# A change to a kernel

A Trainium2 kernel in raw Bass. Each change is traced through the code before it is run; then its result is given, and at the end why.

## The inputs

From the reference program:

~~~python
D_MODEL = 1024
BATCH = 1
SEQ = 256
DEPTH = 2
GRID_W = 64
CTX_LEN = 256
HEAD_DIM = 64
ROPE_THETA = 10000.0
NORM_EPS = 1e-6
NEG_INF = -1e30
SWA_HEADS = 8
SWA_KV_HEADS = 2
WINDOW = 128
BLOCK = 128
RWKV_HEADS = 8
RWKV_WIDTH = RWKV_HEADS * HEAD_DIM
DECAY_LORA = 64
AAA_LORA = 64
GATE_LORA = 128
RWKV_GN_EPS = 64e-5
DIFF_HEADS = 4
DIFF_V_DIM = 2 * HEAD_DIM
DIFF_SUBLN_EPS = 1e-5
N_BRANCHES = 3
D_FF = 2816
N_EXPERTS = 8
TOP_K = 2
D_FF_EXPERT = 3584
MOE_BLOCK = 128
N_DENSE = (DEPTH + 1) // 2
N_MOE = DEPTH // 2
SWA_Q = SWA_HEADS * HEAD_DIM
SWA_KV = SWA_KV_HEADS * HEAD_DIM
RWKV_SPLITS = (RWKV_WIDTH, RWKV_WIDTH, RWKV_WIDTH, DECAY_LORA, DECAY_LORA, AAA_LORA, AAA_LORA, GATE_LORA)
RWKV_COLS = 3 * RWKV_WIDTH + 2 * DECAY_LORA + 2 * AAA_LORA + GATE_LORA
DIFF_QK = DIFF_HEADS * 2 * HEAD_DIM
DIFF_V = DIFF_HEADS * DIFF_V_DIM
IN_SPLITS = (SWA_Q, SWA_KV, SWA_KV, RWKV_COLS, DIFF_QK, DIFF_QK, DIFF_V, N_BRANCHES * D_MODEL)
~~~

The reference program's inputs, by name, type and shape:

~~~text
x: float32 [1, 256, 1024]
c: float32 [1, 1024]
ctx: float32 [1, 256, 1024]
c_ctx: float32 [1024]
ada_w: float32 [2, 1024, 6144]
ada_b: float32 [2, 6144]
pre_mix_g: float32 [2, 1024]
post_mix_g: float32 [2, 1024]
pre_ffn_g: float32 [2, 1024]
post_ffn_g: float32 [2, 1024]
w_in: float32 [2, 1024, 7296]
swa_sink: float32 [2, 8]
rwkv_mu_prev: float32 [2, 1920]
rwkv_mu_next: float32 [2, 1920]
rwkv_w0: float32 [2, 2, 512]
rwkv_w_up: float32 [2, 2, 64, 512]
rwkv_a0: float32 [2, 2, 512]
rwkv_a_up: float32 [2, 2, 64, 512]
rwkv_g_up: float32 [2, 128, 512]
rwkv_k_k: float32 [2, 512]
rwkv_k_a: float32 [2, 512]
rwkv_r_k: float32 [2, 8, 64]
rwkv_lnx_g: float32 [2, 512]
rwkv_lnx_b: float32 [2, 512]
diff_lambda: float32 [2, 4, 64]
diff_subln_g: float32 [2, 128]
proj_swa: float32 [2, 512, 1024]
proj_rwkv: float32 [2, 512, 1024]
proj_diff: float32 [2, 512, 1024]
w_out: float32 [2, 1024, 1024]
ffn_w_gate: float32 [1, 1024, 2816]
ffn_w_up: float32 [1, 1024, 2816]
ffn_w_down: float32 [1, 2816, 1024]
router_w: float32 [1, 1024, 8]
moe_w_gate: float32 [1, 8, 1024, 3584]
moe_w_up: float32 [1, 8, 1024, 3584]
moe_w_down: float32 [1, 8, 3584, 1024]
~~~

## The kernel

This version passes the check below. Parts that the changes do not touch are left out, as marked.

~~~python
import math
from contextlib import ExitStack
import numpy as np
import concourse.bass as bass
from concourse import mybir
D = 1024
T = 512
SEQ = 256
KT = D // 128
HD = 64
CH = 64
NCH = T // CH
FF = 2816
FT = FF // 128
EF = 3584
# ... lines 16 to 21 left out
RT_TILES = RW_COLS // 128
KAPPA = math.exp(-0.5)
BWD = [3, 2, 1, 0, 7, 6, 5, 4]
# ... lines 25 to 50 left out
    eye = np.eye(128, dtype=f)
    blk = np.kron(np.eye(2), np.full((64, 64), 1 / 64)).astype(f)
# ... lines 53 to 64 left out
    stacked = np.concatenate([masks[0] * low, incl, np.ones((128, 2, 64), f)], 2).reshape(128, -1)
# ... lines 66 to 83 left out
        self.banks, self.full, self.free = banks, full, free
# ... lines 85 to 87 left out
    def start(self, name):
        self.starts[name] = self.made
    def begin(self, name):
        self.taken = self.starts[name]
    def claim(self):
        self.due = max(0, self.made - len(self.banks) + 1)
        return self.banks[self.made % len(self.banks)]
    def done(self, name=None):
        self.made += 1
        self.jobs[name] = self.made
    def take(self):
        self.taken += 1
        return self.banks[(self.taken - 1) % len(self.banks)]
# ... lines 101 to 106 left out
        for n, parts in enumerate(chunks):
# ... lines 108 to 111 left out
    def landed(self):
        return self.sems[self.arrived % len(self.sems)], self.in_count[self.arrived]
    def arrive(self):
        self.arrived += 1
        return self.slots[(self.arrived - 1) % len(self.slots)]
    def release(self, ring):
        self.released.append((ring.full, ring.made))
class Halved:
    def __init__(self, sem, name, K, reuse, copies, raw, weight_sum, half, token_sum, tokens_ready=None):
        self.K, self.reuse, self.copies = K, reuse, copies
        self.raw, self.weight_sum, self.half, self.token_sum = raw, weight_sum, half, token_sum
        self.done, self.copied = sem(name + "_half_products"), sem(name + "_halves_copied")
# ... lines 124 to 132 left out
    def __call__(self, sem, k=1):
        self.n[sem.name] = self.n.get(sem.name, 0) + k
        return self.n[sem.name]
def trunk(nc, io, out):
# ... lines 137 to 142 left out
    with ctx:
        def sb(name, shape, dt=f32):
            return ctx.enter_context(nc.sbuf_tensor(name, shape, dt))
        def sem(name):
            return ctx.enter_context(nc.semaphore(name))
        HT = sb("HT", [128, KT, T])
        AT = sb("AT", [128, KT, T])
        SLOTS, SLOT = 3, 4096
        WR = sb("WR", [128, SLOTS, SLOT])
        YA = sb("YA", [128, 4, T])
        YB = sb("YB", [128, 4, T])
        YC = sb("YC", [128, 4, T])
# ... lines 155 to 160 left out
        muc = sb("muc", [128, RT_TILES])
        cvec = sb("cvec", [128, 32])
        sink8, cv2, cv1, cv3 = cvec[:, 8:16], cvec[:, 16:20], cvec[:, 24:28], cvec[:, 28:32]
        RS = sb("RS", [128, 2, T])
# ... lines 165 to 173 left out
        ar = sb("ar", [128, AR_W])
        def V(l, name, i=None):
            a, w = VEC[name]
            a += l * VEC_L
            return vec[:, a:a + w] if i is None else vec[:, a + i:a + i + 1]
# ... lines 179 to 181 left out
        eye, swap, blk, ones = tb("eye"), tb("swap"), tb("blk"), tb("ones")
        masks = tb("masks").rearrange("p (m d c) -> p m d c", m=8, d=2)
        stacked = tb("stacked").rearrange("p (d c) -> p d c", d=2)
        def area(at, n, w=T):
            return ar[:, at:at + n * w].rearrange("p (n w) -> p n w", n=n)
        Rr, Rk, Rv, Rkk = area(0, 4), area(2048, 4), area(4096, 4), area(6144, 4)
        Ra = ar[:, 8192:12288].rearrange("p (d j t) -> p d j t", d=2, j=4)
        CW = CH + 1
        Rc = ar[:, 12288:12288 + 2 * 4 * NCH * CW].rearrange("p (d j c w) -> p d j c w", d=2, j=4, c=NCH)
        TR0 = 12288 + 2 * 4 * NCH * CW
        HTf = HT[:, :, :].rearrange("p k t -> p (k t)")
        tail = [ar[:, TR0 + i * 512:TR0 + i * 512 + 512] for i in range(8)]
        Sst, bonus_tmp = tail[0], tail[7]
        key_rate = tail[1].rearrange("p (d q w) -> p d q w", d=2, q=4)
        BK = [ar[:, TR0 + 1024:TR0 + 2048].rearrange("p (q w) -> p q w", q=8),
              RS[:, :, :].rearrange("p i t -> p (i t)").rearrange("p (q w) -> p q w", q=8)]
        E1, E2, E3 = tail[6], tail[4], tail[5]
        MV = HTf[:, 0:3072].rearrange("p (b n w) -> p b n w", b=2, n=3)
        LT = HTf[:, 3072:3584]
        CC = ar[:, TR0 + 8 * 512:TR0 + 8 * 512 + 8 * CW].rearrange("p (q w) -> p q w", q=8)
        assert TR0 + 8 * 512 + 8 * CW <= AR_W
        tmpO = [HTf[:, 0:512], HTf[:, 512:1024]]
        thw, wdin, adin, gdin, sgd = tail[0:5]
        thw1, adin1 = HTf[:, 1536:2048], HTf[:, 2048:2560]
# ... lines 206 to 211 stand in the diff
        Kd = area(5120, 4)
        Vt = area(7168, 4, 640)
# ... lines 214 to 238 left out
        CAP, NB = 96, 3
        WIDE = (512, 384)
# ... lines 241 to 275 left out
        A = Ring(banks[0:3], sem("a_full"), sem("a_free"))
        V_ = Ring(banks[3:6], sem("v_full"), sem("v_free"))
        S = Ring(banks[6:8], sem("s_full"), sem("s_free"))
# ... lines 279 to 354 left out
        to_pe_a = sem("act_to_pe")
        to_pe_v = sem("vector_to_pe")
        to_act = sem("vector_to_act")
        lam_in, lam_out = sem("exponent_ready"), sem("exponential_ready")
# ... lines 359 to 365 stand in the diff
        centred, decayed = sem("chunk_centred"), sem("chunk_decayed")
        operands_ready, responses_ready = sem("chunk_operands_ready"), sem("chunk_responses_ready")
        pairs_ready, state_ready = sem("turned_pairs_ready"), sem("state_ready")
        turned_ready = sem("inverse_turned")
        bonus_ready = sem("bonus_ready")
# ... lines 371 to 383 left out
        for l in range(2):
# ... lines 385 to 422 left out
            else:
                for e in range(NE):
                    for s_ in range(2):
                        cols = slice(0, 4 * WIDE[0]) if s_ == 0 else slice(4 * WIDE[0], EF)
# ... lines 427 to 429 left out
                    for s_ in range(2):
                        n = WIDE[s_]
                        rows = io["moe_w_down"][0, e, 4 * WIDE[0] * s_:4 * WIDE[0] * s_ + 4 * n, :]
# ... lines 433 to 439 left out
        W = Stream(chunks, w_in, [WR[:, i, :] for i in range(SLOTS)])
        last = [WR[:, (len(chunks) - i) % SLOTS, :] for i in (3, 2, 1)]
# ... lines 442 to 445 left out
        landed, arrive, release = W.landed, W.arrive, W.release
        def lent_tiles(l):
            x, x2 = [WR[:, i, :] for i in lent[l]]
# ... lines 449 to 455 left out
        C0s = (0, SEQ)
# ... lines 457 to 468 left out
        def by_direction(x, i, width, first=0, count=CH):
# ... lines 470 to 475 stand in the diff
            return engine.tensor_tensor(CC.rearrange("p (d j) w -> p d j w", d=2), by_direction(rows, i, CW, 0, CW),
                                        middle.to_broadcast([128, 2, 4, CW]), ALU.subtract)
        marks = {}
# ... lines 479 to 482 left out
        def _(pe):
            seen = Seen()
            pe.wait_ge(vectors_in, 16)
            def mm(o, lhsT, rhs, first, last):
                return pe.matmul(o, lhsT, rhs, start=first, stop=last)
            def ada_product(l, j, ring=S):
                first = l == 0 and j < 4
                if first:
                    pe.wait_ge(*E.landed())
                    w = E.arrive().rearrange("p (k n) -> p k n", k=KT)
                else:
                    pe.wait_ge(*landed())
                    w = arrive().rearrange("p (k n) -> p k n", k=KT)
                bank = ring.claim()
                pe.wait_ge(ring.free, ring.due)
                for k in range(KT):
                    cols = w[:, k, :].rearrange("p (i g c) -> p g i c", g=4, c=32)
# ... lines 500 to 518 left out
            def squares_summed(name, c0, src, order):
# ... lines 520 to 522 left out
                pe.wait_ge(V_.free, V_.due)
# ... lines 524 to 529 left out
            def pair_summed(name, c0, k0, squares, products, squared, logits=False):
                bank = V_.claim()
                if k0 == 0:
                    pe.wait_ge(sw_ready, seen(sw_ready))
                    pe.wait_ge(V_.free, V_.due)
# ... lines 535 to 580 left out
            def spread(name, c0, i=0):
                pe.wait_ge(diag_ready, seen(diag_ready))
                bank = S.claim()
                pe.wait_ge(S.free, S.due)
# ... lines 585 to 630 left out
            def feature_major(w, n_tiles, c0, ring, tag, src=None, first=False, beside=None):
                for i in range(n_tiles):
                    bank = ring.claim()
                    pe.wait_ge(ring.free, ring.due)
                    for k in range(KT):
                        if first and i == 0:
                            pe.wait_ge(at_ready, seen(at_ready))
                        last = mm(bank[:, c0:T], w[:, k, 128 * i:128 * i + 128], (AT if src is None else src)[:, k, c0:T], k == 0,
                                  k == KT - 1)
                    last.then_inc(ring.full, 1)
                    ring.done((tag, i))
# ... lines 642 to 658 stand in the diff
                three = []
                for i in range(3):
                    three.append(V_.claim())
                    pe.wait_ge(V_.free, V_.due)
                    V_.done(("low", l, i))
# ... lines 664 to 690 stand in the diff
                    through(up[:, 0, cols], (thw, thw1)[d], ("decay", d), j)
# ... lines 692 to 704 stand in the diff
                    last = pe.matmul(pair(bank, q, 1 - h if crossed else h), lhs(q, h), rhs(q, h),
# ... lines 706 to 709 left out
            def recurrence(l):
                PB, UV, X, XT, T1, G = lent_tiles(l)
                def against(i, n):
                    b = i % 2
                    bank = []
                    for h in range(2):
                        bank.append(V_.claim())
                        pe.wait_ge(V_.free, V_.due)
                        V_.done(("against", l, i, n + h))
# ... lines 719 to 726 stand in the diff
                    c = CH * (i if q < 4 else BWD[i])
                    last = mm(pair(right_bank, q, 1 - h), Rv[64 * h:64 * h + 64, q % 4, c:c + CH],
                              eye[64 * h:64 * h + 64, 64 * h:64 * h + 64], True, True)
# ... lines 730 to 742 left out
                def level(i, n, beside=None):
# ... lines 744 to 747 left out
                    if beside == "X":
                        pe.wait_ge(operands_ready, seen(operands_ready))
# ... lines 750 to 753 left out
                    for q in range(8):
                        for h in range(2):
                            ins = mm(pair(level_banks[q // 4], q, 1 - h), pair(LT, q, 1 - h), pair(X[n > 0], q, 1 - h), True, True)
                        if q % 4 == 3:
                            ins.then_inc(S.full, 1)
# ... lines 759 to 782 left out
                def inverse_turned(i):
# ... lines 784 to 786 left out
                    for q, h in hq:
# ... lines 788 to 795 stand in the diff
                    V_.done(("y", l, i))
# ... lines 797 to 803 stand in the diff
                        pe.wait_ge(state_ready, seen(state_ready))
                        for q in range(8):
                            for h in range(2):
                                pe.matmul(pair(right_bank, q, 1 - h), pair(MV[:, i % 2, 0, :], q, h), pair(Sst, q, h),
# ... lines 808 to 813 left out
                def from_values(i):
                    pe.wait_ge(V_.free, V_.jobs[("against", l, i, 7)])
                    last = narrow(right_bank, lambda q, h: PB[:, q, h, 0:64], lambda q, h: UV[:, q, h, :], opened=i > 0,
                                  crossed=True)
                    last.then_inc(A.full, 1)
# ... lines 819 to 825 stand in the diff
                               opened=i > 0).then_inc(V_.full, 1)
                def state(i):
                    bank = V_.claim()
                    pe.wait_ge(V_.free, V_.due)
                    narrow(bank, lambda q, h: PB[:, q, h, 128:192], lambda q, h: UV[:, q, h, :]).then_inc(V_.full, 1)
                    V_.done(("state", l, i))
                def bonus(i):
# ... lines 833 to 839 stand in the diff
                    pe.wait_ge(S.free, S.made)
# ... lines 841 to 845 left out
                pe.wait_ge(*landed())
                w = arrive().rearrange("p (k n) -> p k n", k=KT)
                for j in range(4):
                    bank = V_.claim()
                    pe.wait_ge(V_.free, V_.due)
                    for k in range(KT):
# ... lines 852 to 857 left out
                        last = mm(bank, w[:, k, 128 * j:128 * j + 128], AT[:, k, :], k == 0, k == KT - 1)
                    last.then_inc(V_.full, 1)
                    V_.done(("v", l, j))
                    if j:
# ... lines 862 to 868 stand in the diff
                    if i:
# ... lines 870 to 877 left out
                            bonus(i - 1)
# ... lines 879 to 885 stand in the diff
                    inverse_doubled(i, 3)
                    against(i, 4)
                    level(i, 4, "LT" if i < NCH - 1 else None)
# ... lines 889 to 900 left out
            def group_statistic(l, what, j):
                c0 = C0s[l]
                pe.wait_ge(to_pe_v, seen(to_pe_v))
                ring = V_ if what == "mean" else A
                bank = ring.claim()
                pe.wait_ge(ring.free, ring.due)
# ... lines 907 to 916 left out
            def attention_inputs(l):
                c0 = C0s[l]
                w8 = lambda w, n: w[:, 0:KT * n].rearrange("p (k n) -> p k n", k=KT)
                pe.wait_ge(*landed())
# ... lines 921 to 925 left out
                pe.wait_ge(*landed())
# ... lines 927 to 929 left out
                pe.wait_ge(V_.free, V_.due)
# ... lines 931 to 942 left out
                for n in range(2):
                    pe.wait_ge(*landed())
# ... lines 945 to 1455 left out
        def _(act):
# ... lines 1457 to 1460 left out
            def a(ins, s, wait=False):
                own[s.name] = own.get(s.name, 0) + 1
                ins.then_inc(s, 1)
                if wait:
                    act.wait_ge(s, own[s.name])
            def f(out, in_, func, **k):
                return act.activation(out, in_, func, **k)
            def free(ins, name=None):
                ins.then_inc(A.free, 1)
                if name is not None:
                    marks[name] = A.taken
# ... lines 1472 to 1480 left out
            def shifts(c0, m, tiles=range(KT)):
                for k in tiles:
                    for s in range(c0 // SEQ, 2):
                        act.wait_ge(at_scaled, seen(at_scaled))
                        ins = f(AT[:, k, SEQ * s:SEQ * s + SEQ], AT[:, k, SEQ * s:SEQ * s + SEQ], ACT.Identity,
# ... lines 1486 to 1496 left out
            def halves_copied(h, p, part, between=None):
# ... lines 1498 to 1500 left out
                for n, bank, at in ((1, x, 0), (3, x, 1), (4, z, 2)):
                    act.wait_ge(h.done, 7 * p + n)
                    f(part[:, H * at:H * at + H], bank, ACT.Copy).then_inc(h.copied, 1)
                    if between:
                        between(n)
            def halves_out(h, MO, SQ, part):
                for p in range(4):
# ... lines 1508 to 1514 left out
                    f(MO[:, 2 * p + 1, 0:H], x, ACT.Copy).then_inc(h.copied, 1)
                    f(SQ(2 * p + 1)[:, 0:H], x, ACT.Square).then_inc(h.ready, 1)
            def recurrence_inputs(l):
# ... lines 1518 to 1520 left out
                act.wait_ge(V_.free, V_.jobs[("low", l, 0)])
# ... lines 1522 to 1528 stand in the diff
                    act.wait_ge(A.full, A.taken)
                    if n >= 2:
                        act.wait_ge(scanned, 8 * l + n - 1)
                    free(f(sgt[n % 2], bank[:, :], ACT.Sigmoid, bias=V(l, "w0", n)), ("sg", l, n))
# ... lines 1533 to 1548 stand in the diff
                        rates(l, 0)
            def rates(l, i):
                if i:
                    act.wait_ge(operands_ready, 8 * l + i)
                x = Ra[:, :, 0, :]
                p, d, t = x.ap[0], x.ap[1], x.ap[2]
                for j in range(4):
                    x = Ra[:, 0, j, CH * i:CH * i + CH]
                    both = bass.AP(x.tensor, x.offset, [list(p), [d[0] + CH * (BWD[i] - i), 2], [1, CH]])
                    f(key_rate[:, :, j, :], both, ACT.Identity, scale=V(l, "k_a", j), bias=cv1[:, j:j + 1])
            def decays(l, i, d):
                if d == 0:
                    act.wait_ge(centred, seen(centred))
                qs = slice(4 * d, 4 * d + 4)
# ... lines 1563 to 1569 stand in the diff
                f(eS[:, i % 4, 0, qs], Rc[:, d, :, c, 32], ACT.Exp, scale=-KAPPA)
                a(f(eS[:, i % 4, 1, qs], CC[:, qs, CH if d == 0 else 0], ACT.Exp, scale=-KAPPA), decayed)
            def recurrence(l):
                PB, UV, X, XT, T1, G = lent_tiles(l)
# ... lines 1574 to 1611 left out
            def attention_inputs(l):
                c0 = C0s[l]
                for n, (dst, c) in enumerate([(Qs[:, j, :], c0) for j in range(4)] + [(Ks[:, 0, :], 0)] +
                                             [(Qd[:, j, :], c0) for j in range(4)] +
                                             [(Kd[:, j, :], 0) for j in range(4)]):
                    if n >= (5, 9)[l]:
# ... lines 1618 to 1620 left out
                        else:
                            act.wait_ge(qk.done, 7 * p + 7)
                            f(dst[:, 0:H], qk.banks[p][0][:, 0:H], ACT.Copy).then_inc(qk.copied, 1)
# ... lines 1624 to 1804 left out
        def _(dve):
# ... lines 1806 to 1808 left out
            def v(ins, s=None, wait=True):
                s = s or chain[0]
                own[s.name] = own.get(s.name, 0) + 1
                ins.then_inc(s, 1)
                if wait:
                    dve.wait_ge(s, own[s.name])
            def vf(ins, wait=True):
                ins.then_inc(V_.free, 1)
                if wait:
                    dve.wait_ge(V_.free, V_.taken)
# ... lines 1819 to 1830 left out
            def ada_turned(l, j, ring=S):
                bank = ring.take()
                dve.wait_ge(ring.full, ring.taken)
                TT(mods[:, 4 * j:4 * j + 4, :], columns_turned(l, j, bank),
                   V(l, "ada_b")[:, 4 * j:4 * j + 4].unsqueeze(2).to_broadcast([128, 4, 2]), ALU.add).then_inc(ring.free, 1)
# ... lines 1836 to 2020 left out
            def select(e):
                for b in range(2):
                    r = rt[:, b, :]
                    ins = TS(Psel[:, e % 2, b, :], tb("iota")[:, 0:CAP], r[:, 56 + e:57 + e], r[:, 16 + e:17 + e],
                             ALU.is_equal, ALU.mult)
                    v(ins, chain[0] if b == 0 else to_pe_v, wait=False)
# ... lines 2027 to 2058 left out
            def halves_joined(h, p, which, old, MO, part):
# ... lines 2060 to 2062 left out
                v(TT(HM[which][:, f2, b], old[:, f2, b], MO[:, f2, b], ALU.mult), wait=False)
                if p + h.reuse < 4:
# ... lines 2065 to 2078 stand in the diff
                if n == 13:
# ... lines 2080 to 2085 stand in the diff
                v(TT(muc[:, :], V(l, "mu_p"), V(l, "mu_n"), ALU.add))
                v(TS(muc[:, :], muc[:, :], -1.0, 1.0, ALU.mult, ALU.add))
                v(dve.memset(thw[64:128, :], 0.0), wait=False)
                v(dve.memset(YA[:, :, :], 0.0), wait=False)
                if l:
                    dve.wait_ge(spilled, 16)
# ... lines 2092 to 2097 stand in the diff
                    d, j = n // 4, n % 4
                    dve.wait_ge(A.free, marks[("sg", l, n)])
                    sg = sgt[n % 2]
                    for c in range(NCH):
                        lo, hi = CH * c, CH * c + CH
                        if d == 0:
                            o, i_ = Rc[:, d, j, c, 1:CW], sg[:, lo:hi]
                        else:
# ... lines 2106 to 2140 stand in the diff
            def both(x, i):
                c0, c1 = i, BWD[i]
                end = c1 + (1 if c1 > c0 else -1)
                return x.rearrange("p j (c w) -> p c j w", c=NCH)[:, c0:(end if end >= 0 else None):c1 - c0, :, :]
            def per_q(x):
                return x.rearrange("p (q w) -> p q w", q=8)
            def per_d(x):
                return x.rearrange("p (d j) w -> p d j w", d=2)
            def rates_in(l, i):
                dve.wait_ge(decayed, seen(decayed, 2))
                b = i % 2
                v(TT(per_d(BK[b][:, :, 0:64]), both(Rkk, i), by_direction(Ra, i, CH), ALU.mult), wait=False)
# ... lines 2153 to 2156 left out
            def updates(l, i):
                b = i % 2
                for d in range(2):
                    qs = slice(4 * d, 4 * d + 4)
                    v(STT(per_q(MV[:, b, 0, :])[:, qs, :], Rkk[:, :, tokens(i, d)], -1.0, per_q(E2)[:, qs, :], ALU.mult,
                          ALU.mult), wait=False)
            def operands_scaled(l, i):
                b = i % 2
                scaled = BK[b].rearrange("p q (n w) -> p q n w", n=2)
# ... lines 2166 to 2173 stand in the diff
                def dq(x):
                    return x.rearrange("p (d q w) -> p d q w", d=2, q=4)
                def mk(m):
                    return masks[:, m, :, :].unsqueeze(2).to_broadcast([128, 2, 4, CH])
# ... lines 2178 to 2181 left out
                def masked(i, n):
                    for d in range(2):
                        bank = level_banks[d]
                        TT(dq(T1[i % 2])[:, d], step_product(bank)[:, d],
                           masks[:, M_LEVEL + 1 + n, d, :].unsqueeze(1).to_broadcast([128, 4, CH]), ALU.mult).then_inc(S.free, 1)
# ... lines 2187 to 2193 left out
                def kept(i, n0, n1):
                    for n in range(n0, n1):
# ... lines 2196 to 2203 stand in the diff
                    for d in range(2):
                        c = tokens(i, d)
                        ins = TT(YA[:, :, c], bank[:, 256 * d:256 * d + 256].rearrange("p (q w) -> p q w", q=4),
                                 YA[:, :, c], ALU.add)
                    ins.then_inc(V_.free, 1)
                def state(i):
                    e = eS[:, i % 4, 1, :]
                    v(TT(e, e, eS[:, (i + 1) % 4, 0, :], ALU.mult))
                    scale = e.unsqueeze(2).to_broadcast([128, 8, CH])
                    bank = V_.take()
                    dve.wait_ge(V_.full, V_.taken)
                    if i == 0:
                        v(TT(per_q(Sst), per_q(bank[:, :]), scale, ALU.mult), state_ready)
                        dve.sem_inc(V_.free, 1)
                    else:
# ... lines 2219 to 2225 stand in the diff
                        v(dve.tensor_copy(per_q(MV[rows, b, 2, :]), eye[rows, rows].unsqueeze(1).to_broadcast([64, 8, CH])),
                          wait=b == 0)
# ... lines 2228 to 2237 left out
                v(centre_of(dve, 1), centred, wait=False)
# ... lines 2239 to 2248 left out
                for i in range(NCH):
                    if i:
# ... lines 2251 to 2256 left out
                        masked(i, 1)
                        if i < NCH - 1:
# ... lines 2259 to 2268 stand in the diff
                    else:
                        state(i - 1)
# ... lines 2271 to 2284 left out
            def recurrence_output(l):
# ... lines 2286 to 2293 left out
                v(TT(t[:, 2], AT[:, 4:8, H:T], AT[:, 0:4, H:T], ALU.subtract), input_sums_ready, wait=False)
                v(TT(t[:, 3], AT[:, 4:8, 0:H], t[:, 1], ALU.subtract), input_sums_ready, wait=False)
# ... lines 2296 to 2303 left out
                for j in range(4):
                    y = YA[:, j, c0:T]
                    dve.wait_ge(A.free, marks[("gnroot", l, j)])
# ... lines 2307 to 2311 left out
            def attention_inputs(l):
                bank = V_.take()
                dve.wait_ge(V_.full, V_.taken)
                vf(dve.tensor_copy(Vt[:, :, 0:128], bank[:, :].rearrange("p (b n) -> p b n", b=4)), wait=False)
# ... lines 2316 to 2600 left out
            def experts(p, A, V_, S):
# ... lines 2602 to 2633 left out
                def multiplied(e, s_):
                    gate, up = (A, V_) if e % 2 == 0 else (V_, A)
                    for t in range(NB):
# ... lines 2637 to 2639 left out
                        TT(x, x, bank[:, 0:WIDE[s_]], ALU.mult).then_inc(up.free, 1)
                def hidden_turned(e, s_):
                    up = (V_, A)[e % 2]
                    for t in range(NB):
                        dve.wait_ge(up.free, up.jobs[("up", p, e, s_, t)])
# ... lines 2645 to 2676 left out
        def _(pool):
            ptt = pool.tensor_tensor
            own = {}
            def step(ins, s=pool_step):
                own[s.name] = own.get(s.name, 0) + 1
# ... lines 2682 to 2694 stand in the diff
                for i in range(NCH):
# ... lines 2696 to 2706 stand in the diff
            pool.dma_start(RES[:, :, :], xt).then_inc(reloaded, 16)
            pool.wait_ge(h_ready, 2 * KT)
            pool.dma_start(spill.rearrange("(k p) t -> p k t", p=128), HT[:, :, SEQ:T]).then_inc(spilled, 16)
# ... lines 2710 to 2712 left out
            pool.dma_start(RES[:, :, SEQ:T], spill.rearrange("(k p) t -> p k t", p=128)).then_inc(reloaded, 16)
        @block.sync
        def _(sp):
# ... lines 2716 to 2758 left out
            for i in range(4):
                k = slice(2 * i, 2 * i + 2)
                sp.wait_ge(h_ready, 3 * KT + 2 * i + 2)
                sp.dma_start(out.rearrange("(k p) t -> p k t", p=128)[:, k, :], HT[:, k, SEQ:T]).then_inc(stored, 16)
# ... lines 2763 to 2768 left out
    cols = lambda x: np.asarray(x, f).reshape(-1, 128).T
# ... lines 2770 to 2787 left out
def kernel(**inputs):
# ... lines 2789 to 2792 left out
    io = {n: nc.dram_tensor("in_" + n, a.shape, mybir.dt.float32, kind="ExternalInput").ap() for n, a in arrays.items()}
# ... lines 2794 to 2797 left out
~~~

## The check

Each version is built for the chip and then run in the instruction-level simulator with its race detector on. The run must end, and the outputs must be finite and agree with the reference within bounds. A version can fail by a data race, a semaphore race, a deadlock, NaN or inf, wrong values, a read of memory that it has not written, or a refusal by the build. The simulator fills memory that was never written with NaN and refuses most reads of bytes that still belong to an earlier tile.

## Change 1, to the kernel above

~~~diff
--- before.py
+++ after.py
@@ -206,6 +206,7 @@
         kktmp = [HTf[:, 2560:3072], HTf[:, 3072:3584], tail[5], tail[6]]
         sgt = [HTf[:, 0:512], HTf[:, 512:1024]]
         onesw = HTf[:, 1024:1024 + CH]
+        heads = HTf[:, 3712:3840]
         first_cols, early_cols, input_cols = ar[:, 16384:16512], ar[:, 4096:4224], HTf[:, 3584:3712]
         Qs, Qd = area(0, 4), area(2048, 4)
         Ks = area(4096, 2)
@@ -359,7 +360,6 @@
         to_pool = sem("vector_to_pool")
         roped = sem("tile_rotated")
         scanned = sem("decays_scanned")
-        kk_read = sem("key_root_read")
         p_ready = sem("p_ready")
         m_ready = sem("m_ready")
         es_ready = sem("es_ready")
@@ -470,6 +470,10 @@
             p, d, j = x.ap[0], x.ap[1], x.ap[2]
             at = x.offset + width * i + first
             return bass.AP(x.tensor, at, [list(p), [d[0] + width * (BWD[i] - i), 2], [j[0], 4], [1, count]])
+        def emits(l, i):
+            return l == 0 or i >= 4
+        def parts(l, i):
+            return slice(0, 3, 1 if emits(l, i) else 2)
         def centre_of(engine, i):
             rows = Rc.rearrange("p d j c w -> p d j (c w)")
             middle = by_direction(rows, i, CW, 32, 1)
@@ -642,17 +646,19 @@
                     if beside:
                         beside(i)
             def recurrence_inputs(l):
-                def tile(w, i, name):
-                    bank = V_.claim()
-                    pe.wait_ge(V_.free, V_.due)
+                def tile(w, i, name, ring=V_):
+                    bank = ring.claim()
+                    pe.wait_ge(ring.free, ring.due)
+                    t = slice(C0s[l] if name == "r" else 0, T)
                     for k in range(KT):
-                        last = mm(bank, w[:, k, 128 * i:128 * i + 128], AT[:, k, :], k == 0, k == KT - 1)
-                    last.then_inc(V_.full, 1)
-                    V_.done((name, l, i))
+                        last = mm(bank[:, t], w[:, k, 128 * i:128 * i + 128], AT[:, k, t], k == 0, k == KT - 1)
+                    last.then_inc(ring.full, 1)
+                    ring.done((name, l, i))
                 def through(lhs, rhs, name, j):
                     bank = A.claim()
                     pe.wait_ge(A.free, A.due)
-                    mm(bank, lhs, rhs, True, True).then_inc(A.full, 1)
+                    t = slice(C0s[l] if name == "gate_up" else 0, T)
+                    mm(bank[:, t], lhs, rhs[:, t], True, True).then_inc(A.full, 1)
                     A.done((name, l, j))
                 pe.wait_ge(*landed())
                 w = arrive()[:, 0:KT * 384].rearrange("p (k n) -> p k n", k=KT)
@@ -664,27 +670,33 @@
                 for k in range(KT):
                     pe.wait_ge(at_ready, seen(at_ready))
                     for i in range(3):
-                        last = mm(three[i], w[:, k, 128 * i:128 * i + 128], AT[:, k, :], k == 0, k == KT - 1)
+                        t = slice(C0s[l] if i == 2 else 0, T)
+                        last = mm(three[i][:, t], w[:, k, 128 * i:128 * i + 128], AT[:, k, t], k == 0, k == KT - 1)
                         if k == KT - 1:
                             last.then_inc(V_.full, 1)
                     if l == 0:
                         beside_low(k)
                 release(V_)
+                def key_norms():
+                    bank = A.claim()
+                    pe.wait_ge(A.free, A.due)
+                    pe.wait_ge(to_pe_v, seen(to_pe_v, 4))
+                    for j in range(4):
+                        last = mm(bank[32 * j:32 * j + 32, :], blk[:, 48:80], kktmp[j], True, True)
+                    last.then_inc(A.full, 1)
+                    A.done(("kknorm", l))
+                def key_units(j):
+                    bank = V_.claim()
+                    pe.wait_ge(V_.free, V_.due)
+                    rows = slice(32 * j, 32 * j + 32)
+                    mm(bank, heads[rows, :], RS[rows, 1, :], True, True).then_inc(V_.full, 1)
+                    V_.done(("unit", l, j))
                 pe.wait_ge(tables_in, 48 if l else 32)
+                S.start(("inputs", l))
                 if l == 0:
-                    S.start(("inputs", l))
                     ada_product(l, 4)
-                for n in range(8):
+                def rates_through(n):
                     d, j = n // 4, n % 4
-                    if j == 0:
-                        pe.wait_ge(*landed())
-                        w = arrive().rearrange("p (k n) -> p k n", k=KT)
-                    tile(w, j, ("k", "r")[d])
-                    if n == 0:
-                        pe.wait_ge(*landed())
-                        up = arrive()[:, 0:3 * 512].rearrange("p (i n) -> p i n", i=3)
-                    if n == 3:
-                        release(V_)
                     cols = slice(128 * j, 128 * j + 128)
                     if n == 0:
                         pe.wait_ge(to_pe_a, seen(to_pe_a))
@@ -692,13 +704,33 @@
                     if n == 0:
                         pe.wait_ge(V_.free, V_.jobs[("low", l, 2)])
                     through(up[:, 1, cols], (adin, adin1)[d], ("rate", d), j)
-                    if n >= 4:
+                for n in range(8):
+                    d, j = n // 4, n % 4
+                    if j == 0:
+                        pe.wait_ge(*landed())
+                        w = arrive().rearrange("p (k n) -> p k n", k=KT)
+                    if n == 6:
+                        rates_through(7)
                         pe.wait_ge(to_pe_v, seen(to_pe_v))
-                        through(blk, kktmp[j], "kknorm", j)
+                        key_units(0)
+                    if n == 7:
+                        for u in range(1, 4):
+                            key_units(u)
+                    tile(w, j, ("k", "r")[d], S if n == 0 else V_)
+                    if n == 0:
+                        pe.wait_ge(*landed())
+                        up = arrive()[:, 0:3 * 512].rearrange("p (i n) -> p i n", i=3)
+                        rates_through(0)
+                    if n == 3:
+                        release(V_)
+                    if n < 6:
+                        rates_through(n + 1)
                     if n == 4:
+                        key_norms()
                         pe.wait_ge(to_pe_a, seen(to_pe_a))
-                    if n >= 4:
-                        through(up[:, 2, cols], sgd, "gate_up", j)
+                    if n in (4, 5):
+                        for u in (2 * n - 8, 2 * n - 7):
+                            through(up[:, 2, 128 * u:128 * u + 128], sgd, "gate_up", u)
                 release(A)
             def narrow(bank, lhs, rhs, opened=False, more=False, crossed=False):
                 for q, h in hq:
@@ -719,8 +751,8 @@
                     for q in (n, n + 1):
                         for h in range(2):
                             rows = slice(64 * h, 64 * h + 64)
-                            last = mm(bank[h][:, 192 * (q - n):192 * (q - n) + 192].rearrange("p (n w) -> p n w", n=3),
-                                      BK[b][rows, q, :], MV[rows, b, :, 64 * q:64 * q + 64], True, True)
+                            last = mm(bank[h][:, 192 * (q - n):192 * (q - n) + 192].rearrange("p (n w) -> p n w", n=3)[:, parts(l, i), :],
+                                      BK[b][rows, q, :], MV[rows, b, parts(l, i), 64 * q:64 * q + 64], True, True)
                             if q == n + 1:
                                 last.then_inc(V_.full, 1)
                 def value_turned(i, q, h):
@@ -788,8 +820,6 @@
                         last = mm(pair(gram_bank, q, 1 - h), pair(t1, q, 1 - h), pair(x, q, 1 - h), True, True)
                     last.then_inc(A.full, 1)
                     A.done(("XT", l, i))
-                def emits(i):
-                    return not (l == 1 and i < 4)
                 def y_bank(i):
                     bank = V_.claim()
                     pe.wait_ge(V_.free, V_.due)
@@ -797,7 +827,7 @@
                     return bank
                 def from_state(i):
                     bank = None
-                    if i and emits(i):
+                    if i and emits(l, i):
                         bank = y_bank(i)
                     pe.wait_ge(A.free, A.jobs[("vt", l, i, 1)])
                     if i:
@@ -819,7 +849,7 @@
                     A.done(("G", l, i))
                 def y_of_chunk(i, bank):
                     pe.wait_ge(A.free, A.jobs[("U", l, i, 1)])
-                    if emits(i):
+                    if emits(l, i):
                         if bank is None:
                             bank = y_bank(i)
                         narrow(bank, lambda q, h: UV[:, q, h, :], lambda q, h: PB[:, q, h, 64:128],
@@ -833,7 +863,8 @@
                     bank = V_.claim()
                     pe.wait_ge(V_.free, V_.due)
                     pe.wait_ge(bonus_ready, seen(bonus_ready))
-                    mm(bank, blk, bonus_tmp, True, True).then_inc(V_.full, 1)
+                    t = slice(C0s[l], T)
+                    mm(bank[:, t], blk, bonus_tmp[:, t], True, True).then_inc(V_.full, 1)
                     V_.done(("bonus", l, i))
                 def gram_alone(i):
                     pe.wait_ge(operands_ready, seen(operands_ready))
@@ -862,7 +893,8 @@
                         level(0, j - 1)
                 pe.wait_ge(V_.free, V_.jobs[("v", l, 3)])
                 inverse_doubled(0, 2, values=True)
-                pe.wait_ge(responses_ready, seen(responses_ready))
+                if emits(l, 0):
+                    pe.wait_ge(responses_ready, seen(responses_ready))
                 against(0, 0)
                 ybank = None
                 for i in range(NCH):
@@ -879,7 +911,8 @@
                         level(i, 2)
                         state(i - 1)
                         inverse_doubled(i, 2, values=True)
-                        pe.wait_ge(responses_ready, seen(responses_ready))
+                        if emits(l, i):
+                            pe.wait_ge(responses_ready, seen(responses_ready))
                         against(i, 0)
                     level(i, 3, "X" if i < NCH - 1 else None)
                     against(i, 2)
@@ -1522,7 +1555,8 @@
                 f(thw[0:64, :], wdin[0:64, :], ACT.Tanh)
                 a(f(thw1[64:128, :], wdin[64:128, :], ACT.Tanh), to_pe_a)
                 act.wait_ge(V_.free, V_.jobs[("low", l, 2)])
-                a(f(sgd, gdin, ACT.Sigmoid), to_pe_a)
+                t = slice(C0s[l], T)
+                a(f(sgd[:, t], gdin[:, t], ACT.Sigmoid), to_pe_a)
                 for n in range(8):
                     d, j = n // 4, n % 4
                     bank = A.take()
@@ -1533,16 +1567,15 @@
                     bank = A.take()
                     act.wait_ge(A.full, A.taken)
                     free(f(Ra[:, d, j, :], bank[:, :], ACT.Sigmoid, bias=V(l, "a0", n)), ("rate", l, n))
-                    if n >= 4:
+                    if n == 5:
                         bank = A.take()
                         act.wait_ge(A.full, A.taken)
-                        if j:
-                            act.wait_ge(kk_read, 4 * l + j)
-                        free(f(RS[:, 0, :], bank[:, :], ACT.Sqrt, scale=64.0), ("kkroot", l, j))
-                    if n >= 4:
-                        bank = A.take()
-                        act.wait_ge(A.full, A.taken)
-                        free(f(YB[:, j, :], bank[:, :], ACT.Copy), ("g", l, j))
+                        free(f(RS[:, 0, :], bank[:, :], ACT.Sqrt, scale=64.0), ("kkroot", l))
+                    if n in (5, 6):
+                        for u in (2 * n - 10, 2 * n - 9):
+                            bank = A.take()
+                            act.wait_ge(A.full, A.taken)
+                            free(f(YB[:, u, t], bank[:, t], ACT.Copy), ("g", l, u))
                 for d in range(2):
                     decays(l, 0, d)
                     if d == 0:
@@ -1563,7 +1596,8 @@
                 inc = slice(1, CW) if d == 0 else slice(0, CH)
                 exc = slice(0, CH) if d == 0 else slice(1, CW)
                 v = lambda x: x.rearrange("p (q w) -> p q w", q=8)[:, qs, :]
-                f(v(E1), CC[:, qs, inc], ACT.Exp, scale=-KAPPA)
+                if emits(l, i):
+                    f(v(E1), CC[:, qs, inc], ACT.Exp, scale=-KAPPA)
                 f(v(E2), CC[:, qs, exc], ACT.Exp, scale=-KAPPA)
                 f(v(E3), CC[:, qs, inc], ACT.Exp, scale=KAPPA)
                 c = i if d == 0 else BWD[i]
@@ -2065,14 +2099,15 @@
                     output_weights(h, p + h.reuse)
                 dve.wait_ge(h.copied, 4 * p + 4)
                 v(TT(HM[which][:, f2, a], old[:, f2, a], MO[:, f2, a], ALU.mult), hm_ready, wait=False)
-            def shifted(l, n):
-                bank = V_.take()
-                dve.wait_ge(V_.full, V_.taken)
+            def shifted(l, n, ring=V_):
+                bank = ring.take()
+                dve.wait_ge(ring.full, ring.taken)
                 x = ([Rr[:, j, :] for j in range(4)] + [Rk[:, j, :] for j in range(4)] + [Rv[:, j, :] for j in range(4)] +
                      [wdin, adin, gdin])[n]
-                v(TS(x, bank[:, :], muc[:, n:n + 1], None, ALU.mult))
-                x2 = x.rearrange("p (s t) -> p s t", s=2)
-                b2 = bank[:, :].rearrange("p (s t) -> p s t", s=2)
+                t = slice(C0s[l] if n < 4 or n == 14 else 0, T)
+                v(TS(x[:, t], bank[:, t], muc[:, n:n + 1], None, ALU.mult))
+                x2 = x[:, t].rearrange("p (s t) -> p s t", t=SEQ)
+                b2 = bank[:, t].rearrange("p (s t) -> p s t", t=SEQ)
                 v(STT(x2[:, :, 1:SEQ], b2[:, :, 0:SEQ - 1], V(l, "mu_p", n), x2[:, :, 1:SEQ], ALU.mult, ALU.add))
                 ins = STT(x2[:, :, 0:SEQ - 1], b2[:, :, 1:SEQ], V(l, "mu_n", n), x2[:, :, 0:SEQ - 1], ALU.mult,
                           ALU.add)
@@ -2080,6 +2115,9 @@
                     v(ins)
                     v(dve.tensor_copy(adin1[64:128, :], adin[64:128, :]))
                     vf(dve.memset(adin[64:128, :], 0.0))
+                elif ring is S:
+                    ins.then_inc(S.free, 1)
+                    dve.wait_ge(S.free, S.taken)
                 else:
                     vf(ins)
             def recurrence_inputs(l):
@@ -2092,6 +2130,10 @@
                 v(dve.memset(thw1[0:64, :], 0.0), wait=False)
                 v(dve.memset(adin1[0:64, :], 0.0), wait=False)
                 v(dve.memset(onesw, 1.0), wait=False)
+                for j in range(4):
+                    rows = slice(32 * j, 32 * j + 32)
+                    v(dve.tensor_copy(heads[rows, :].rearrange("p (h w) -> p h w", h=2),
+                                      eye[rows, 32 * j:32 * j + 32:16].unsqueeze(2).to_broadcast([32, 2, 64])))
                 for d in range(2):
                     v(dve.memset(Rc[:, d, :, :, 0 if d == 0 else CH], 0.0))
                 def scans(n):
@@ -2106,35 +2148,48 @@
                             o, i_ = Rc[:, d, j, c, CH - 1::-1], (sg[:, hi - 1:lo - 1:-1] if lo else sg[:, hi - 1::-1])
                         ins = dve.tensor_tensor_scan(o, onesw, i_, 0.0, ALU.mult, ALU.add)
                         v(ins, dve_step if c < NCH - 1 else scanned, wait=False)
+                def key_roots():
+                    dve.wait_ge(A.free, marks[("kkroot", l)])
+                    v(TS(RS[:, 1, :], RS[:, 0, :], 1e-12, None, ALU.max))
+                    v(dve.reciprocal(RS[:, 1, :], RS[:, 1, :]), to_pe_v)
                 def key_unit(j):
-                    dve.wait_ge(A.free, marks[("kkroot", l, j)])
-                    v(TS(RS[:, 1, :], RS[:, 0, :], 1e-12, None, ALU.max), kk_read)
-                    v(dve.reciprocal(RS[:, 1, :], RS[:, 1, :]))
-                    v(TT(Rkk[:, j, :], Rkk[:, j, :], RS[:, 1, :], ALU.mult))
+                    bank = V_.take()
+                    dve.wait_ge(V_.full, V_.taken)
+                    vf(TT(Rkk[:, j, :], Rkk[:, j, :], bank[:, :], ALU.mult))
                 for n in (12, 13, 14):
                     shifted(l, n)
+                S.begin(("inputs", l))
                 if l == 0:
-                    S.begin(("inputs", l))
+                    ada_turned(l, 4)
                 for n in range(8):
-                    shifted(l, 4 + n if n < 4 else n - 4)
-                    if n == 0 and l == 0:
-                        ada_turned(l, 4)
+                    if n == 6:
+                        scans(7)
+                        dve.wait_ge(scanned, 8 * l + 8)
+                        v(centre_of(dve, 0), centred, wait=False)
+                        key_unit(0)
+                    if n == 7:
+                        for j in range(1, 4):
+                            key_unit(j)
+                    shifted(l, 4 + n if n < 4 else n - 4, S if n == 0 else V_)
                     if n < 4:
                         v(TS(Rkk[:, n, :], Rk[:, n, :], V(l, "k_k", n), None, ALU.mult))
                         v(TT(kktmp[n], Rkk[:, n, :], Rkk[:, n, :], ALU.mult), to_pe_v)
-                    scans(n)
-                    if n >= 4:
-                        key_unit(n - 4)
-                dve.wait_ge(scanned, 8 * l + 8)
+                    if n == 0:
+                        v(TS(cv2, V(l, "k_a"), -2.0, 2.0, ALU.mult, ALU.add))
+                        v(TT(cv2, cv2, V(l, "r_k"), ALU.mult), wait=False)
+                        v(TT(cv3, V(l, "k_a"), V(l, "r_k"), ALU.mult), wait=False)
+                        v(TS(cv1, V(l, "k_a"), -1.0, 1.0, ALU.mult, ALU.add))
+                        scans(0)
+                    if n < 6:
+                        scans(n + 1)
+                    if n == 4:
+                        key_roots()
                 dve.wait_ge(A.free, marks[("rate", l, 7)])
-                v(TS(cv2, V(l, "k_a"), -2.0, 2.0, ALU.mult, ALU.add))
-                v(TT(cv2, cv2, V(l, "r_k"), ALU.mult), wait=False)
-                v(TT(cv3, V(l, "k_a"), V(l, "r_k"), ALU.mult), wait=False)
-                v(TS(cv1, V(l, "k_a"), -1.0, 1.0, ALU.mult, ALU.add))
-            def bonus_out(j):
+            def bonus_out(l, j):
                 bank = V_.take()
                 dve.wait_ge(V_.full, V_.taken)
-                STT(YC[:, j, :], bank[:, :], 64.0, Rv[:, j, :], ALU.mult, ALU.mult).then_inc(V_.free, 1)
+                t = slice(C0s[l], T)
+                STT(YC[:, j, t], bank[:, t], 64.0, Rv[:, j, t], ALU.mult, ALU.mult).then_inc(V_.free, 1)
             def tokens(i, d):
                 c = i if d == 0 else BWD[i]
                 return slice(CH * c, CH * c + CH)
@@ -2166,8 +2221,9 @@
                 v(TT(scaled, scaled, per_q(E3).unsqueeze(2).to_broadcast([128, 8, 2, 64]), ALU.mult), operands_ready,
                   wait=False)
             def responses(l, i):
-                v(TT(per_d(per_q(MV[:, i % 2, 1, :])), both(Rr, i), per_d(per_q(E1)), ALU.mult), responses_ready,
-                  wait=False)
+                if emits(l, i):
+                    v(TT(per_d(per_q(MV[:, i % 2, 1, :])), both(Rr, i), per_d(per_q(E1)), ALU.mult), responses_ready,
+                      wait=False)
             def recurrence(l):
                 PB, UV, X, XT, T1, G = lent_tiles(l)
                 eyes = MV[:, 0, 2, :]
@@ -2196,8 +2252,14 @@
                         bank = V_.take()
                         dve.wait_ge(V_.full, V_.taken)
                         q, h = n // 2 * 2, n % 2
-                        TT(PB[:, q:q + 2, h, :], bank[:, 0:384].rearrange("p (q w) -> p q w", q=2),
-                           stacked[:, q // 4, :].unsqueeze(1).to_broadcast([128, 2, 192]), ALU.mult).then_inc(V_.free, 1)
+                        if emits(l, i):
+                            TT(PB[:, q:q + 2, h, :], bank[:, 0:384].rearrange("p (q w) -> p q w", q=2),
+                               stacked[:, q // 4, :].unsqueeze(1).to_broadcast([128, 2, 192]), ALU.mult).then_inc(V_.free, 1)
+                        else:
+                            x = PB[:, q:q + 2, h, :].rearrange("p q (n w) -> p q n w", n=3)[:, :, 0:3:2, :]
+                            y = bank[:, 0:384].rearrange("p (q n w) -> p q n w", q=2, n=3)[:, :, 0:3:2, :]
+                            m = stacked[:, q // 4, :].rearrange("p (n w) -> p n w", n=3)[:, 0:3:2, :]
+                            TT(x, y, m.unsqueeze(1).to_broadcast([128, 2, 2, 64]), ALU.mult).then_inc(V_.free, 1)
                 def emitted(i):
                     bank = V_.take()
                     dve.wait_ge(V_.full, V_.taken)
@@ -2219,7 +2281,6 @@
                         TT(Sst, bank[:, :], Sst, ALU.add).then_inc(V_.free, 1)
                         dve.wait_ge(V_.free, V_.taken)
                         v(TT(per_q(Sst), per_q(Sst), scale, ALU.mult), state_ready, wait=False)
-                v(centre_of(dve, 0), centred, wait=False)
                 for b in range(2):
                     for h in range(2):
                         rows = slice(64 * h, 64 * h + 64)
@@ -2259,10 +2320,10 @@
                             operands_scaled(l, i + 1)
                             responses(l, i + 1)
                         turned(i, 1)
-                        if not (l == 1 and i - 1 < 4):
+                        if emits(l, i - 1):
                             emitted(i - 1)
                         if i <= 4:
-                            bonus_out(i - 1)
+                            bonus_out(l, i - 1)
                     masked(i, 2)
                     if i == 0:
                         v(dve.memset(UV[0:64, :, :, :], 0.0), uv_cleared, wait=False)
@@ -2682,13 +2743,14 @@
                 ins.then_inc(s, 1)
                 pool.wait_ge(s, own[s.name])
             def bonus(l, j):
-                t = bonus_tmp
+                c = slice(C0s[l], T)
+                t = bonus_tmp[:, c]
                 if j:
                     pool.wait_ge(V_.free, V_.jobs[("bonus", l, j - 1)])
-                step(ptt(t, Ra[:, 0, j, :], Ra[:, 1, j, :], ALU.add))
+                step(ptt(t, Ra[:, 0, j, c], Ra[:, 1, j, c], ALU.add))
                 step(pool.tensor_scalar(t, t, cv3[:, j:j + 1], cv2[:, j:j + 1], ALU.mult, ALU.add))
-                step(ptt(t, t, Rk[:, j, :], ALU.mult))
-                step(ptt(t, t, Rr[:, j, :], ALU.mult), bonus_ready)
+                step(ptt(t, t, Rk[:, j, c], ALU.mult))
+                step(ptt(t, t, Rr[:, j, c], ALU.mult), bonus_ready)
             def recurrence(l):
                 XT = lent_tiles(l)[3]
                 four = lambda x: x.rearrange("p (d q w) -> p d q w", d=2, q=4)
@@ -2696,11 +2758,14 @@
                     pool.wait_ge(S.free, S.jobs[("gram", l, i, "LT")])
                     step(ptt(four(XT[0]), four(LT), masks[:, M_PAIR_T, :, :].unsqueeze(2).to_broadcast([128, 2, 4, CH]),
                              ALU.mult), pairs_ready)
+                    if i + 2 < NCH:
+                        if emits(l, i + 1):
+                            pool.wait_ge(responses_ready, (8 - 3 if l else 1) + i + 1)
+                        else:
+                            pool.wait_ge(operands_ready, 8 * l + i + 2)
+                        centre_of(pool, i + 2).then_inc(centred, 1)
                     if i < 4:
                         bonus(l, i)
-                    if i + 2 < NCH:
-                        pool.wait_ge(responses_ready, 8 * l + i + 2)
-                        centre_of(pool, i + 2).then_inc(centred, 1)
             xt = io["xt"].rearrange("(k p) t -> p k t", p=128)
             recurrence(0)
             pool.wait_ge(to_pool, 1)
~~~

### Trace

1. The hunks in order.
 - `heads = HTf[:, 3712:3840]` is new scratch in HT.
 - `kk_read` goes. `emits(l, i)` and `parts(l, i)` become shared.
 - PE `recurrence_inputs`: r and gate run on columns `C0s[l]:T`; k tile 0 moves to ring S; `key_norms` uses one A bank; `key_units` uses four V_ jobs; rates run one trip ahead.
 - PE `against` uses `parts`; the `responses_ready` waits become conditional; bonus is sliced.
 - ACT: one `kkroot`; gate copies regrouped at n=5,6; E1 conditional.
 - DVE: `shifted` takes a ring and a slice; `heads` is built; key roots, `centre_of(dve, 0)` and the cv writes move; `kept` skips the middle part.
 - Pool: bonus is sliced; the centre comes before the bonus, with new wait counts.

2. Ring A order. PE issues (sg, rate) 0 and 1 in trip 0, then 2, 3, 4 in trips 1 to 3. Trip 4 issues pair 5, the norm, gates 0,1; trip 5 pair 6 and gates 2,3; trip 6 pair 7. ACT takes pairs 0..5, then at n=5 `kkroot` and gates 0,1; at n=6 pair 6 and gates 2,3; at n=7 pair 7. The orders agree. The total is 16+1+4=21 jobs against 24 before, the same remainder over three banks.

3. Ring V_ order. PE: low ×3, tiles 1..5, unit 0, tile 6, units 1..3, tile 7. DVE: `shifted` 12..14, n=1..5, `key_unit(0)`, n=6, units 1..3, n=7. They agree. The total is 14 against 11, again the same remainder over three. On S in layer 0 PE issues `ada_product(l, 4)` then tile 0, and DVE runs `ada_turned(l, 4)` then `shifted(..., S)`. In layer 1 both begin at `S.start`/`S.begin`, so `dve.wait_ge(S.free, S.taken)` counts the same jobs. The parity of S changes. Does the recurrence's use of the pair care? `gram_alone` waits `S.free, S.made`, that is for every earlier job. The definition of `level_banks` is left out; the displayed wait drains S either way.

4. Can the run-ahead deadlock? ACT's sg n waits `8 * l + n - 1`, so sg 2 needs scans 0, which DVE runs in trip 0 after tile 0. Middle: sg 5 needs scans 3, run in DVE trip 2; DVE trip 4 then runs scans 5 and `key_roots`, which needs `kkroot`. That needs the norm, which PE issues in its trip 4 before anything waits for the reciprocal. Last: sg 7 needs scans 5, done in DVE trip 4; PE issues pair 7 before it waits for the reciprocal. DVE trip 6 needs sg 7 before unit 0, and PE issues it before unit 0. There is no cycle.

5. `to_pe_v`: four increments from kktmp and one from the reciprocal, met by `seen(to_pe_v, 4)` and one more. `to_pe_a` remains two and two. These counts close.

6. Numbers in the key norm. `blk[:, 48:80]` holds sixteen columns of head 0 and sixteen of head 1, so rows 32j..32j+15 hold the head 0 mean and the next sixteen head 1. Four writes fill quadrants 0..3 of one bank, each with its own `start`; the Trainium skill on PSUM says groups in different quadrants are independent. TensorE matmuls complete in program order, so the increment on the last suffices. ACT reads all 128 rows, all written, with scale 64. `heads` is one where p mod 32 equals 16h, over columns 64h..64h+63, so `heads[rows]` transposed times `RS[rows, 1]` spreads the reciprocal of head h over its 64 rows. Start partitions 0, 32, 64, 96 are legal row and column tiles per the TensorE page. `key_unit` has one PSUM operand. Values match the old norm.

7. Who wrote `heads` and `eye`? DVE copies `heads` with waits, and `to_pe_v` comes later, so PE is ordered. Does `heads` overlap anything named? `input_cols` ends at 3712, LT at 3584, MV at 3072: not these. The spill covers columns 256..511 of each k; `heads` lies in k=7, columns 128..255, after the `spilled` wait anyway. Is `eye` loaded when DVE reads it in layer 0? The only printed wait on `tables_in` is PE's, later. DVE's earlier waits and the table loads are left out, so this stays a risk and not a finding.

8. Early `centred`. ACT may now start decays while DVE still runs trips 6 and 7. It writes E1=tail[6], E2=tail[4], E3=tail[5], key_rate=tail[1]. Are kktmp[3], kktmp[2] and sgd still read? ACT reaches `decays` only after taking the norm and all gates through `A.full`, so PE has read them. `cv1` is written with a wait in DVE trip 0, before `centred`. Scans 7 is complete by `dve.wait_ge(scanned, 8 * l + 8)`. `Ra` is ACT's own earlier output. BK[1] overlays RS; its DVE writes come after unit 3 in DVE order. Closed.

9. Pool counts. Layer 0, trip i waits responses i+2: chunk i+1 is increment i+2. Layer 1 at i=3 waits 5+4=9, the first layer-1 increment (8+1, chunk 4); at i=5 it waits 11, chunk 6. For i=0..2 it waits operands 8+i+2, which chunk i+1 supplies. Does that cover E2 reads? In the loop `operands_scaled` and `responses` are adjacent; the old order by responses needed `updates` before it, hence before `operands_scaled` too. E3's read is that instruction itself. E1 is not written for chunks 0..3; chunk 4 is its first use in the layer.

10. Pool order: trip 1 waits for responses 2, while PE trip 1 waits for bonus 0. Bonus 0 belongs to pool trip 0, whose centre needs only DVE work issued before DVE trip 0. No cycle forms.

11. PE without the responses wait: `against(0,0)` follows `gram_alone`'s or a level's `operands_ready`, which by step 9 also follows `updates`. The identity third is retained in MV. `responses_ready` is incremented 8+4 times and waited for as often.

12. Layer 1 partial data. Emitting chunks 4..7 have backward chunks 7..4, all in columns 256..511, where Rr is written. `against` fills parts 0 and 2, `kept` reads 0 and 2, and PB 64:128 is read only by `y_of_chunk` under `emits`. `parts` views match: [128,2,64] against [64,2,64] on the columns. YB and YC are written in `C0s[l]:T`; the visible output reads `YA[:, j, c0:T]`, and the YB and YC readers are left out. Bonus slices agree on Pool, PE and DVE.

13. Weight release: k is released after tile 3, and S tile 0 precedes it on PE. The third release, on A, falls to up, whose last use is pair 7, the last A job. The remaining releases are left out.

14. Forecast: no fault follows from the printed lines. The riskiest new access whose order is printed is the early decays over tail[4..6], closed by ACT's own `act.wait_ge(A.full, A.taken)` for the norm and gates. What remains open is the `eye` read in layer 0, possible only if no left-out wait orders it; a pass is expected, a data race next.

Verdict before the run: it passes the check (chance of passing: 77 in 100).

### Result

The version failed with a data race.

~~~text
RaceCondition: Single-core race (core 0)
READ(ar) without proper synchronization with prior op WRITE(ar) which is Activation instruction #50, but this READ is only synchronized with Activation instructions through #49.
Prior Instruction I-27824 : ACT Activation wait:S[a_full]>=25 out=[dt.float32@ar_set+11776:[[21064, 128], [1, 512]]] in=[dt.float32@bank0_set:[[512, 128], [1, 512]], dt.float32@vec_set+125:[[310, 128], [1, 1]], 1, 0] func=ActivationFunctionType.Sigmoid  update:S[a_free]++1
Current Instruction I-27834 : ACT Activation out=[dt.float32@ar_set+17152:[[21064, 128], [256, 2], [1, 64]]] in=[dt.float32@ar_set+9728:[[21064, 128], [2240, 2], [1, 64]], dt.float32@cvec_set+27:[[32, 128], [1, 1]], dt.float32@vec_set+133:[[310, 128], [1, 1]], 0] func=ActivationFunctionType.Identity 
~~~

## Trying a fix

The later instruction is `rates(l, 0)` for j=3: it writes `key_rate` at 17152 and reads `Ra` from 9728 with stride 2240, so its second half starts at 11968. The prior one, Activation #50, is rate 7, which writes `Ra[:, 1, 3, :]` at 11776. Both run on ACT, but ACT is synchronized only through #49. Formerly DVE waited for `marks[("rate", l, 7)]` before `centre_of(dve, 0)`, so ACT's `centred` wait covered that write. The change moves the centre ahead of that wait, into trip 6, where `scanned` reaches only sg 7, and makes rate 7 the last A job. Step 8's "own earlier output" does not order the read. ACT must wait for rate 7's own completion; placed in `rates`, this keeps the early centre and decays. No other printed read has the slip: Pool's `Ra` reads follow DVE's rate wait.

~~~diff
--- before.py
+++ after.py
@@ -1584,4 +1584,6 @@
                 if i:
                     act.wait_ge(operands_ready, 8 * l + i)
+                else:
+                    act.wait_ge(A.free, marks[("rate", l, 7)])
                 x = Ra[:, :, 0, :]
                 p, d, t = x.ap[0], x.ap[1], x.ap[2]
~~~

The mark is recorded by ACT's own `free` before `rates(l, 0)` is built, and rate 7's increment is the one that reaches it, so the wait covers the write in both layers. It needs no later work, so it adds no deadlock, and it adds no increment. The layer 0 `heads` copy ran earlier without a report. Still open are layer 1's early `heads` write and the left-out readers of YB, YC and `level_banks`; a pass is likelier than not. Chance of passing: 80 in 100.

The patched version passed the check.

The pass confirms that the missing wait was the reported fault, and the check found no second one behind it; the patched version was not run on a chip. The added wait cures the fault. It keeps the early centre and the first decays, and gives up only the overlap of rate 7 with `rates(l, 0)`. Moving `dve.wait_ge(A.free, marks[("rate", l, 7)])` ahead of `v(centre_of(dve, 0), centred, wait=False)` would also serve, but would delay `centred`.

## Why change 1 failed

Off TensorE, issue order on one engine does not order a read after a compute instruction's write: the reader needs a wait or an explicit drain that covers the writer's completion. The Trainium skill's VectorE page states this for reads after writes on one engine. Before the change a detour through DVE supplied it, since `centred` was raised only after DVE had waited for the last rate.

Chip harm is unclear: in layer 0 five activations of `decays` and three of `rates` lie between the two. That page measured one intervening operation clearing such a hazard on DVE, which does not settle it for ACT.

The trace in hindsight. Step 8 went wrong. It asked the right question about early `centred`, then closed the read with "`Ra` is ACT's own earlier output", which assumes that ACT's earlier write is complete when a later ACT instruction reads it. Two printed facts showed otherwise: `free(f(Ra[:, d, j, :], ...), ("rate", l, n))` has no wait after it, and the moved block left DVE's wait for that mark behind the new place of `centre_of(dve, 0)`.

Step 14 inherits the error in "no fault follows from the printed lines". The wait it names, `act.wait_ge(A.full, A.taken)`, shows that PE finished and so protects the tail slices from PE reads, but it says nothing of ACT's own write of rate 7.

The open question of step 7, `eye` in layer 0, has the same lines in the patched version, which the race detector accepted; what orders them there is not printed. The ring totals of steps 2 and 3 and the Pool counts of step 9 recount correctly.

To carry over. When a semaphore increment is moved ahead of a wait on its producing engine, list every write that the increment used to certify, including the waiting engine's own earlier writes, and find other completion ordering for each one whose bytes the waiting engine goes on to use.
